# A change to a kernel

A Trainium2 kernel in raw Bass. Each change is traced through the code before it is run; then its result is given, and at the end why.

## The inputs

From the reference program:

~~~python
D_MODEL = 1024
BATCH = 1
SEQ = 256
DEPTH = 2
RET_HEADS = 4
RET_HEAD_DIM = D_MODEL // 8
D_RET = RET_HEADS * RET_HEAD_DIM
RET_CHUNK = 128
ROPE_BASE = 10000.0
POOL_WINDOWS = (2, 4, 8, 16)
POOL_GROUPS = 4
POOL_GROUP_DIM = D_MODEL // 8
D_POOL = POOL_GROUPS * POOL_GROUP_DIM
POOL_OUT_GROUP_DIM = D_MODEL // POOL_GROUPS
D_CONV = D_MODEL // 2
CONV_WIDTH = 31
D_FF = 2816
N_BRANCHES = 3
EPS = 1e-6
D_IN = 4 * D_RET + D_POOL + 2 * D_CONV + N_BRANCHES * D_MODEL
kernel_name = "hybrid_retention_pool_conformer_macaron"
_drawn_inputs = setup_inputs
def setup_inputs(seed: int = 0) -> dict:
    key = jax.random.key(seed)
    ks = jax.random.split(key, 24)
    f32 = jnp.float32
    L, D = DEPTH, D_MODEL
    def nrm(k, shape, scale):
        return jax.random.normal(k, shape, f32) * scale
    def gain(k, shape):
        return 1.0 + 0.05 * jax.random.normal(k, shape, f32)
    return {
        "x": jax.random.normal(ks[0], (BATCH, SEQ, D), f32),
        "positions": jnp.broadcast_to(jnp.arange(SEQ, dtype=jnp.int32)[None, :], (BATCH, SEQ)),
        "norm_ffn1": gain(ks[1], (L, D)),
        "w_ffn1_in": nrm(ks[2], (L, D, 2 * D_FF), D ** -0.5),
        "w_ffn1_out": nrm(ks[3], (L, D_FF, D), D_FF ** -0.5),
        "norm_mix": gain(ks[4], (L, D)),
        "w_in": nrm(ks[5], (L, D, D_IN), D ** -0.5),
        "gate_bias": nrm(ks[6], (L, N_BRANCHES * D), 0.02),
        "w_ret_out": nrm(ks[7], (L, D_RET, D), D_RET ** -0.5),
        "w_pool": nrm(ks[8], (L, POOL_GROUPS, POOL_GROUP_DIM, POOL_OUT_GROUP_DIM), POOL_GROUP_DIM ** -0.5),
        "pool_scale": gain(ks[9], (L, D)),
        "conv_w": nrm(ks[10], (L, CONV_WIDTH, D_CONV), CONV_WIDTH ** -0.5),
        "conv_b": nrm(ks[11], (L, D_CONV), 0.02),
        "conv_ln_g": gain(ks[12], (L, D_CONV)),
        "conv_ln_b": nrm(ks[13], (L, D_CONV), 0.02),
        "w_conv_out": nrm(ks[14], (L, D_CONV, D), D_CONV ** -0.5),
        "w_out": nrm(ks[15], (L, D, D), D ** -0.5),
        "norm_ffn2": gain(ks[16], (L, D)),
        "w_ffn2_in": nrm(ks[17], (L, D, 2 * D_FF), D ** -0.5),
        "w_ffn2_out": nrm(ks[18], (L, D_FF, D), D_FF ** -0.5),
        "norm_final": gain(ks[19], (D,)),
    }
def setup_inputs(seed=0):
    import zlib
    import numpy as np
    out = dict(_drawn_inputs(seed))
    spreads = {}
    factors = {'gate_bias': 8.0, 'conv_b': 3.251, 'conv_ln_b': 7.02}
    for name, (base, spread) in spreads.items():
        noise = np.random.default_rng([zlib.crc32(name.encode()), seed]).standard_normal(out[name].shape)
        drawn = base * np.exp(spread * noise) if base else spread * noise
        out[name] = __import__('jax').numpy.asarray(drawn.astype(out[name].dtype))
    for name, factor in factors.items():
        out[name] = (out[name] * factor).astype(out[name].dtype)
    return out
~~~

## The kernel

This version passes the check below. Parts that the changes do not touch are left out, as marked.

~~~python
from contextlib import ExitStack
import concourse.bass as bass
import numpy as np
from concourse import mybir
ALU = mybir.AluOpType
ACT = mybir.ActivationFunctionType
F32 = mybir.dt.float32
F32R = mybir.dt.float32r
BF16 = mybir.dt.bfloat16
I32 = mybir.dt.int32
U8 = mybir.dt.uint8
P = 128
L = 2
D = 1024
S = 256
T = S // P
KT = D // P
F = 2816
FT = F // P
FB = F // 256
HEADS, DH = 4, 128
GROUPS = 4
CH = 4
TAPS = 31
PAD = TAPS - 1
NB = 512
EPS = 1e-6
ROPE_BASE = 10000.0
WINDOWS = (2, 4, 8, 16)
OUT_CHUNKS = [list(range(4)), [4, 5]] + [list(range(k, k + 4)) for k in range(6, FT, 4)]
FFN_CHUNKS = FB + len(OUT_CHUNKS)
MIX = FFN_CHUNKS
# ... lines 33 to 35 left out
CHUNKS = FFN2 + FFN_CHUNKS
HALVES = 2 * CHUNKS
ALL_HALVES = L * HALVES
HALF_AT = 2048
HALF = P * HALF_AT
W_IN_BLOCK = {M_A: 5, M_B: 6, M_Q: 0, M_K: 1, M_V: 2, M_G: 3, M_P: 4, M_GATE_POOL: 9,
              M_GATE_POOL + 1: 10, M_GATE_RET: 7, M_GATE_RET + 1: 8, M_GATE_CONV: 11,
              M_GATE_CONV + 1: 12}
POOLED, RET, CONV = 0, 1, 2
GATE_OF = {POOLED: 1, RET: 0, CONV: 2}
M_GATE = [M_GATE_POOL, M_GATE_RET, M_GATE_CONV]
M_BRANCH = [M_POOL, M_RET, M_CONV]
RAWS = 7
HIGHS = 5
HALF_SIZE = dict.fromkeys(range(CHUNKS), 2048)
HALF_SIZE[FB + 1] = HALF_SIZE[FFN2 + FB + 1] = 1024
HALF_SIZE[M_POOL] = 512
IN_BANK = {g: g % 2 for g in range(FB)}
# ... lines 54 to 56 left out
def out_bank(n):
    return 1 - n
PAR_GAIN = {0: 0, 1: KT, 3: 2 * KT}
PAR_CONV_W = 3 * KT
PAR_CONV_B = PAR_CONV_W + CH * TAPS
PAR_LN_G = PAR_CONV_B + CH
PAR_LN_B = PAR_LN_G + CH
PARAMS = PAR_LN_B + CH
TWO_PI_PARTS = []
# ... lines 66 to 71 left out
ANGLES_READY = 1 + T + 2 + len(TWO_PI_PARTS) + 1
ROUND = 1.5 * 2.0 ** 23
PI_BELOW = 3.1415925
NORM_AT = {0: 0, 1: 1, 3: 2}
ADDS_BEFORE = {0: CHUNKS - 1, 1: MIX - 1, 3: FFN2 - 1}
def trunk(nc, x_in, positions, weights_in, gate_bias, pool_scale, norm_final, params, ident_in,
          inv_freq_in, decay_in, band_in, out):
    with ExitStack() as ctx:
        def sb(name, shape, dt=F32):
            return ctx.enter_context(nc.sbuf_tensor(name, shape, dt))
        def sem(name):
            return ctx.enter_context(nc.semaphore(name))
# ... lines 84 to 92 left out
        band = sb("band", [P, GROUPS, S + P])
# ... lines 94 to 119 left out
        def place(name, shape, dt=F32):
            t = nc.alloc_sbuf_tensor_at(name, shape, dt, offset=end[0])
            end[0] += 4 * int(np.prod(shape[1:]))
            return t
        raw = place("raw", [P, RAWS, HALF_AT])
# ... lines 125 to 138 left out
        pin = place("pin", [P, T, NB])
# ... lines 140 to 151 left out
        acc = ctx.enter_context(nc.psum_tensor("acc", [P, T, 2, NB], F32))
        tr = ctx.enter_context(nc.psum_tensor("tr", [P, 2, NB], F32))
        ret = ctx.enter_context(nc.psum_tensor("ret", [P, T, NB], F32))
        x_landed = [[sem(f"x_landed{t}{c}") for c in (0, 1)] for t in range(T)]
        ident_landed = sem("ident_landed")
        par_landed = sem("par_landed")
        pos_landed = sem("pos_landed")
        tables_landed = sem("tables_landed")
        raw_landed = [sem(f"raw_landed{i}") for i in range(RAWS)]
        first_landed = [sem(f"first_landed{i}") for i in range(6)]
        bias_landed = sem("bias_landed")
        scale_landed = sem("scale_landed")
        stored = sem("stored")
        hi_split = sem("hi_split")
        lo_split = sem("lo_split")
        first_hi = sem("first_hi")
        first_lo = sem("first_lo")
        pool_scaled = sem("pool_scaled")
        front_used = sem("front_used")
        mm_done = sem("mm_done")
        taken = [[sem(f"acc_taken{t}{b}") for b in (0, 1)] for t in range(T)]
        tr_full = sem("tr_full")
        tr_taken = [sem(f"tr_taken{b}") for b in (0, 1)]
        x_hi_ready = sem("x_hi_ready")
# ... lines 176 to 213 left out
        PRODUCT = {}
        USE_OF_BANK = {}
        TURN = {}
        uses = [[0, 0] for _ in range(T)]
        def gain(l, norm, k):
            if l == 0 and norm == 0:
                return ident_gain[:, P + k:P + k + 1]
            return par[:, l, PAR_GAIN[norm] + k:PAR_GAIN[norm] + k + 1]
        def tokens(t):
            return slice(t * P, (t + 1) * P)
        def columns(n):
            return slice(n * NB, (n + 1) * NB)
        def bank(name):
            return tr[:, TURN[name] % 2, :]
        def size(hf):
            return HALF_SIZE[hf // 2 % CHUNKS]
        def wait_half_used(e, hf):
            l, g, second = hf // HALVES, hf // 2 % CHUNKS, hf % 2
            if g == M_POOL:
                e.wait_ge(mm_done, PRODUCT[l, g, 1, second])
            elif second:
                e.wait_ge(mm_done, PRODUCT[l, g, 1, 1 if (l, g, 1, 1) in PRODUCT else 0])
            else:
                e.wait_ge(front_used, l * (CHUNKS - 1) + g + (g < M_POOL))
        def wait_product(e, l, g, t, n=0):
            e.wait_ge(mm_done, PRODUCT[l, g, t, n])
        def wait_acc_taken(e, l, g, t, n=0):
            b, before = USE_OF_BANK[l, g, t, n]
            e.wait_ge(taken[t][b], before + 1)
        def wait_tr_full(e, name):
            e.wait_ge(tr_full, TURN[name] + 1)
        def wait_tr_taken(e, name):
            e.wait_ge(tr_taken[TURN[name] % 2], TURN[name] // 2 + 1)
        block = ctx.enter_context(nc.Block())
        @block.tensor
        def _(pe):
            def done(mm, key):
                mm.then_inc(mm_done, 1)
                PRODUCT[key] = len(PRODUCT) + 1
            def wait_acc_free(l, g, t, n, b):
                before = uses[t][b]
                USE_OF_BANK[l, g, t, n] = b, before
                uses[t][b] += 1
                pe.wait_ge(taken[t][b], before)
            def wait_tr_free(name):
                k = len(TURN)
                TURN[name] = k
                pe.wait_ge(tr_taken[k % 2], k // 2)
            def product(o, lhs, rhs, first, last):
                (a_hi, a_lo), (b_hi, b_lo) = lhs, rhs
                nc.tensor.matmul(o, a_hi, b_hi, start=first, stop=False)
                nc.tensor.matmul(o, a_hi, b_lo, start=False, stop=False)
                return nc.tensor.matmul(o, a_lo, b_hi, start=False, stop=last)
            def weights(hf, a, n):
                s = slice(a, a + n)
                return w_hi[:, hf % HIGHS, s], w_lo[:, hf % RAWS, s]
            def xT(k, t):
                return xT_hi[:, k, tokens(t)], xT_lo[:, k, tokens(t)]
            def in_block(l, g, t, norm=None, mid={}):
                b = IN_BANK[g]
                wait_acc_free(l, g, t, 0, b)
                for k in range(KT):
                    hf = l * HALVES + 2 * g + k // 4
                    if t == 0 and hf < 2 and k < KT - 1:
                        pe.wait_ge(first_lo, k + 1)
                    elif t == 0 and hf == 1:
                        pe.wait_ge(lo_split, 1)
                    elif t == 0 and k % 4 == 0:
                        pe.wait_ge(lo_split, hf)
                    if norm is not None and k % 4 == 0:
                        wait_tr_taken(pe, ("x", l, norm, t, k // 4))
                    mm = product(acc[:, t, b, :], xT(k, t), weights(hf, k % 4 * NB, NB),
                                 k == 0, k == KT - 1)
                    if t == 1 and k == 3:
                        mm.then_inc(front_used, 1)
                    if k == KT - 1:
                        done(mm, (l, g, t, 0))
                    if k in mid:
                        mid[k]()
            def wide(l, g, use, t, lhs, ks, first, last, mid={}):
                m = len(ks) // 2
                for n in (0, 1):
                    b = out_bank(n)
                    if first:
                        wait_acc_free(l, use, t, n, b)
                    for i, k in enumerate(ks):
                        hf = l * HALVES + 2 * g + i // m
                        if t == 0 and n == 0 and i % m == 0:
                            pe.wait_ge(lo_split, hf)
                        mm = product(acc[:, t, b, :], lhs(k, t),
                                     weights(hf, i % m * D + n * NB, NB),
                                     first and i == 0, last and i == len(ks) - 1)
                        if t == 1 and n == 1 and i == m - 1:
                            mm.then_inc(front_used, 1)
                        if i == len(ks) - 1 and (last or t == n == 1):
                            done(mm, (l, g, t, n if last else 0))
                        if (n, i) in mid:
                            mid[n, i]()
            def transpose4(name, sources):
                wait_tr_free(name)
                for i, s in enumerate(sources):
                    mm = nc.tensor.transpose(bank(name)[:, i * P:(i + 1) * P], s, ident)
                mm.then_inc(tr_full, 1)
            def turn_x(l, norm, t, c):
                if l == 0 and norm == 0:
                    pe.wait_ge(x_landed[t][c], 16)
                elif norm == 0:
                    wait_acc_taken(pe, l - 1, FFN2 + FB, t, c)
                else:
                    wait_acc_taken(pe, l, FB if norm == 1 else M_OUT, t, c)
                transpose4(("x", l, norm, t, c),
                           [x[:, t, (4 * c + i) * P:(4 * c + i + 1) * P] for i in range(4)])
            def turn_merged(l, t, c):
                pe.wait_ge(merged_all, l * 4 + 2 * t + c + 1)
                transpose4(("m", l, t, c), [merged[:, t, c, i * P:(i + 1) * P] for i in range(4)])
            def turn_h(l, f, b):
                for t in range(T):
                    wait_acc_taken(pe, l, f * FFN2 + b, t)
                transpose4(("h", l, f, b),
                           [h[:, t, c * P:(c + 1) * P] for c in (0, 1) for t in range(T)])
            def turn_u(l, t):
                pe.wait_ge(u_ready, l * T + t + 1)
                transpose4(("u", l, t), [ua[:, t, c * P:(c + 1) * P] for c in range(CH)])
            def turn_qk(l, i, t):
                pe.wait_ge(rot_ready, l * 2 * T + i * T + t + 1)
                transpose4(("qk"[i], l, t), [qk[:, i, t, c * P:(c + 1) * P] for c in range(HEADS)])
            def turn_ret(l, t):
                pe.wait_ge(ret_ready, l * T + t + 1)
                transpose4(("ret", l, t), [ua[:, t, c * P:(c + 1) * P] for c in range(HEADS)])
            def turn_y(l, t):
                pe.wait_ge(conv_step, (l + 1) * CH * TAPS)
                transpose4(("y", l, t), [y[:, c, tokens(t)] for c in range(CH)])
# ... lines 346 to 348 left out
                transpose4(("yn", l, i), [pin[:, t, (2 * i + c) * P:(2 * i + c + 1) * P]
                                          for c in (0, 1) for t in range(T)])
            def hT(k, t):
                return hT_hi[:, k, tokens(t)], hT_lo[:, k, tokens(t)]
            def ffn(l, f, after):
                g0, norm = f * FFN2, 3 * f
                in_block(l, g0, 0, norm, {3: lambda: turn_x(l, norm, 1, 0),
                                          5: lambda: turn_x(l, norm, 1, 1)} if l + f == 0 else
                         {1: lambda: turn_x(l, norm, 1, 0), 4: lambda: turn_x(l, norm, 1, 1)})
                in_block(l, g0, 1, norm)
                for b in range(1, FB):
                    in_block(l, g0 + b, 0)
                    turn_h(l, f, b - 1)
                    in_block(l, g0 + b, 1)
                final = len(OUT_CHUNKS) - 1
                for i, ks in enumerate(OUT_CHUNKS):
                    g = g0 + FB + i
                    if i:
                        wait_tr_taken(pe, ("h", l, f, ks[-1] // 2))
                        wait_tr_taken(pe, ("h", l, f, ks[-1] // 2 - 1))
                    else:
                        wait_tr_taken(pe, ("h", l, f, 1))
                        wait_tr_taken(pe, ("h", l, f, 0))
                    mid = {}
                    if i == final and after:
                        mid = {(0, 0): lambda: turn_x(*after, 0, 0),
                               (0, 2): lambda: turn_x(*after, 0, 1)}
                    wide(l, g, g0 + FB, 0, hT, ks, i == 0, i == final)
                    if i == 0:
                        turn_h(l, f, FB - 1)
                    wide(l, g, g0 + FB, 1, hT, ks, i == 0, i == final, mid)
            def side(k, t):
                return sideT_hi[:, k, tokens(t)], sideT_lo[:, k, tokens(t)]
            def pooled(l, i):
# ... lines 383 to 386 left out
                    wait_acc_taken(pe, l, M_P, t)
                wait_tr_free(name)
                for c in (0, 1):
                    grp = 2 * i + c
                    s = slice(grp * P, (grp + 1) * P)
                    o = bank(name)[:, c * S:(c + 1) * S]
                    nc.tensor.matmul(o, pin[:, 0, s], band[:, grp, 0:S], start=True, stop=False)
                    mm = nc.tensor.matmul(o[:, P:S], pin[:, 1, s], band[:, grp, S:S + P],
                                          start=False, stop=True)
                mm.then_inc(tr_full, 1)
            def scores(l, hd):
                name = ("scores", l, hd)
                wait_tr_taken(pe, ("k", l, 0))
                wait_tr_taken(pe, ("k", l, 1))
                wait_tr_free(name)
                nc.tensor.matmul(bank(name)[:, 0:S], qkT[:, 1, hd, 0:P], qkT[:, 0, hd, :],
                                 start=True, stop=True)
                nc.tensor.matmul(bank(name)[:, S:S + P], qkT[:, 1, hd, P:S], qkT[:, 0, hd, P:S],
                                 start=True, stop=True).then_inc(tr_full, 1)
            def inner(l, hd):
                wait_tr_taken(pe, ("scores", l, hd))
# ... lines 408 to 414 left out
                nc.tensor.matmul(ret[:, 1, s], st[:, hd % 2, S:S + P], v[:, 1, s],
                                 start=False, stop=True).then_inc(inner_done, 1)
            def pool_product(l):
                for t in range(T):
                    for n in (0, 1):
# ... lines 420 to 422 left out
                        if t == 0:
                            pe.wait_ge(lo_split, hf)
                        wait_tr_taken(pe, ("pooled", l, n))
                        for grp in (2 * n, 2 * n + 1):
# ... lines 427 to 430 left out
            def mixer(l):
                in_block(l, M_A, 0, 1, {1: lambda: turn_x(l, 1, 1, 0),
                                        4: lambda: turn_x(l, 1, 1, 1)})
                in_block(l, M_A, 1, 1)
                in_block(l, M_B, 0)
                in_block(l, M_B, 1, mid={3: lambda: turn_u(l, 0)})
                in_block(l, M_Q, 0, mid={3: lambda: turn_u(l, 1)})
                in_block(l, M_Q, 1)
                in_block(l, M_K, 0)
                in_block(l, M_K, 1)
                in_block(l, M_V, 0)
                in_block(l, M_V, 1, mid={3: lambda: turn_qk(l, 0, 0)})
                in_block(l, M_G, 0, mid={3: lambda: turn_qk(l, 0, 1)})
                in_block(l, M_G, 1, mid={3: lambda: turn_qk(l, 1, 0)})
                in_block(l, M_P, 0, mid={3: lambda: turn_qk(l, 1, 1)})
                in_block(l, M_P, 1, mid={3: lambda: scores(l, 0), 5: lambda: scores(l, 1)})
                in_block(l, M_GATE_POOL, 0, mid={3: lambda: inner(l, 0), 4: lambda: inner(l, 1),
                                                 5: lambda: pooled(l, 0),
                                                 7: lambda: pooled(l, 1)})
                in_block(l, M_GATE_POOL, 1, mid={3: lambda: scores(l, 2), 5: lambda: scores(l, 3)})
                in_block(l, M_GATE_POOL + 1, 0, mid={3: lambda: inner(l, 2),
                                                     5: lambda: inner(l, 3)})
                in_block(l, M_GATE_POOL + 1, 1)
                pool_product(l)
                in_block(l, M_GATE_RET, 0, mid={3: lambda: turn_ret(l, 0),
                                                6: lambda: turn_ret(l, 1)})
                in_block(l, M_GATE_RET, 1)
                in_block(l, M_GATE_RET + 1, 0)
                in_block(l, M_GATE_RET + 1, 1)
                for t in range(T):
                    wait_tr_taken(pe, ("ret", l, t))
                    wide(l, M_RET, M_RET, t, side, range(4), True, True)
                in_block(l, M_GATE_CONV, 0)
                in_block(l, M_GATE_CONV, 1, mid={5: lambda: turn_y(l, 0), 7: lambda: turn_y(l, 1)})
                in_block(l, M_GATE_CONV + 1, 0)
                in_block(l, M_GATE_CONV + 1, 1, mid={2: lambda: turn_yn(l, 0),
                                                     3: lambda: turn_yn(l, 1)})
                pe.wait_ge(conv_lo_ready, l * 2 + 2)
                wide(l, M_CONV, M_CONV, 0, side, range(4), True, True)
                wide(l, M_CONV, M_CONV, 1, side, range(4), True, True,
                     {(0, 1): lambda: turn_merged(l, 0, 0), (1, 1): lambda: turn_merged(l, 0, 1)})
                wait_tr_taken(pe, ("m", l, 0, 0))
                wide(l, M_OUT, M_OUT, 0, xT, range(4), True, False,
                     {(0, 2): lambda: turn_merged(l, 1, 0), (1, 1): lambda: turn_merged(l, 1, 1)})
                wait_tr_taken(pe, ("m", l, 1, 0))
                wide(l, M_OUT, M_OUT, 1, xT, range(4), True, False)
                wait_tr_taken(pe, ("m", l, 0, 1))
                wide(l, M_OUT + 1, M_OUT, 0, xT, range(4, 8), False, True)
                wait_tr_taken(pe, ("m", l, 1, 1))
                wide(l, M_OUT + 1, M_OUT, 1, xT, range(4, 8), False, True,
                     {(0, 0): lambda: turn_x(l, 3, 0, 0), (0, 2): lambda: turn_x(l, 3, 0, 1)})
            def keep_busy(n):
                warm = scale_row[:].bitcast(BF16)
                for _ in range(n):
                    nc.tensor.matmul(ret[:, 0, :], warm[:, 0:P], warm[:, 0:NB], start=True, stop=True)
            pe.wait_ge(warm_set, 1)
            keep_busy(6)
            pe.wait_ge(ident_landed, 16)
            turn_x(0, 0, 0, 0)
            keep_busy(2)
            turn_x(0, 0, 0, 1)
            keep_busy(6)
            for l in range(L):
                ffn(l, 0, (l, 1))
                mixer(l)
                ffn(l, 1, (l + 1, 0) if l + 1 < L else None)
        @block.sync
        def _(sp):
            def x_part(t, c):
                return x_in.rearrange("a (t p) d -> p (a t) d", p=P)[:, t, columns(c)]
            def half_in(hf):
                return weights_in[hf * HALF:(hf + 1) * HALF].rearrange("(p n) -> p n", p=P)
            sp.dma_start(x[:, 0, columns(0)], x_part(0, 0)).then_inc(x_landed[0][0], 16)
            for i in range(4):
                sp.dma_start(raw[:, 0, columns(i)], half_in(0)[:, columns(i)]
                             ).then_inc(first_landed[i], 16)
            for i in (0, 1):
                s = slice(i * D, (i + 1) * D)
                sp.dma_start(raw[:, 1, s], half_in(1)[:, s]).then_inc(first_landed[4 + i], 16)
            for c in (0, 1):
                sp.dma_start(x[:, 1, columns(c)], x_part(1, c)).then_inc(x_landed[1][c], 16)
            for hf in range(2, ALL_HALVES):
                if hf >= RAWS:
                    wait_half_used(sp, hf - RAWS)
                n = size(hf)
                sp.dma_start(raw[:, hf % RAWS, 0:n], half_in(hf)[:, 0:n]
                             ).then_inc(raw_landed[hf % RAWS], 16)
            for t in range(T):
                sp.wait_ge(out_ready[1], t + 1)
                sp.dma_start(out.rearrange("a (t p) d -> p (a t) d", p=P)[:, t, columns(1)],
                             weighted[:, t, columns(1)]).then_inc(stored, 16)
            sp.wait_ge(stored, 16 * 2 * T)
        @block.scalar
        def _(act):
            def x_part(t, c):
                return x_in.rearrange("a (t p) d -> p (a t) d", p=P)[:, t, columns(c)]
            act.dma_start(ident_gain[:, 0:P + KT], ident_in).then_inc(ident_landed, 16)
            act.dma_start(x[:, 0, columns(1)], x_part(0, 1)).then_inc(x_landed[0][1], 16)
            nc.scalar.preload_act_table_set("silu_and_others")
            def cast(hf):
                if hf >= ALL_HALVES:
                    return
                n = size(hf)
                act.wait_ge(raw_landed[hf % RAWS], 16 * (hf // RAWS + (hf % RAWS > 1)))
                if hf // 2 % CHUNKS == M_POOL:
                    act.wait_ge(pool_scaled, 2 * (hf // HALVES) + hf % 2 + 1)
                if hf >= HIGHS:
                    wait_half_used(act, hf - HIGHS)
                nc.scalar.copy(w_hi[:, hf % HIGHS, 0:n], raw[:, hf % RAWS, 0:n]
                               ).then_inc(hi_split, 1)
            def cast_first(i):
                hf, s = i // 4, columns(i % 4)
                if i < 4:
                    act.wait_ge(first_landed[i], 16)
                elif i % 2 == 0:
                    act.wait_ge(first_landed[2 + i // 2], 16)
                nc.scalar.copy(w_hi[:, hf, s], raw[:, hf, s]
                               ).then_inc(first_hi if i < 7 else hi_split, 1)
            def x_high(l, norm, t, c):
                wait_tr_full(act, ("x", l, norm, t, c))
                for i in range(4):
                    k = 4 * c + i
                    nc.scalar.activation(xT_hi[:, k, tokens(t)],
                                         bank(("x", l, norm, t, c))[:, i * P:(i + 1) * P],
                                         ACT.Copy, scale=gain(l, norm, k)
                                         ).then_inc(x_hi_ready, 1)
            def square(l, norm, t):
                for c in (0, 1):
                    if l == 0 and norm == 0:
                        act.wait_ge(x_landed[t][c], 16)
                    elif norm == 0:
                        wait_acc_taken(act, l - 1, FFN2 + FB, t, c)
                    else:
                        wait_acc_taken(act, l, FB if norm == 1 else M_OUT, t, c)
                at = l * 6 + 2 * NORM_AT[norm] + t
                if at:
                    act.wait_ge(meansq_ready, at)
                nc.scalar.activation(squares[:], x[:, t, :], ACT.Square, scale=D ** -0.5,
                                     accum_out=meansq[:, t:t + 1]).then_inc(meansq_ready, 1)
# ... lines 570 to 578 left out
                else:
                    wait_acc_taken(act, l, g - 1, t)
                wait_product(act, l, g, t)
                nc.scalar.activation(silu_gate[:, t, :], acc[:, t, IN_BANK[g], 0:256],
                                     ACT.Silu, scale=rs[:, t:t + 1]).then_inc(silu_ready, 1)
            def begin(l, norm, g):
                x_high(l, norm, 1, 0)
                x_high(l, norm, 1, 1)
                if l == 0 and norm == 0:
                    square(l, norm, 0)
                    for hf in (2, 3):
                        cast(hf)
                cast(l * HALVES + 2 * g + 4)
                square(l, norm, 1)
            def finish(l, norm, hf):
                cast(hf)
                x_high(l, norm, 0, 0)
                x_high(l, norm, 0, 1)
                square(l, norm, 0)
                cast(hf + 1)
            def ffn(l, f, after):
                g0 = f * FFN2
                for b in range(FB):
                    hf = l * HALVES + 2 * (g0 + b) + 4
                    if b == 0:
                        begin(l, 3 * f, g0)
                    else:
                        silu(l, f, b - 1, 1)
                        cast(hf)
                    silu(l, f, b, 0)
                    if b:
                        h_high(l, f, b - 1)
                    cast(hf + 1)
                for i in range(len(OUT_CHUNKS) - 1):
                    hf = l * HALVES + 2 * (g0 + FB + i) + 4
                    if i == 0:
                        silu(l, f, FB - 1, 1)
                    cast(hf)
                    if i == 0:
                        h_high(l, f, FB - 1)
                    cast(hf + 1)
                if after:
                    if l == f == 0:
                        act.wait_ge(par_landed, 16)
                    finish(*after, l * HALVES + 2 * (g0 + FFN_CHUNKS - 1) + 4)
            def take(l, g, t, dst, func=ACT.Copy, scale=None):
                wait_product(act, l, g, t)
                b = IN_BANK[g]
# ... lines 627 to 642 left out
            def gate_tanh(l, br, n, t):
                wait_acc_taken(act, l, M_GATE[br] + n, t)
                z = gates[:, t, columns(n)]
                nc.scalar.activation(z, z, ACT.Tanh, scale=0.5).then_inc(gate_ready, 1)
            def side_high(name, s, k):
                wait_tr_full(act, name)
                nc.scalar.copy(s, bank(name).rearrange("p (k n) -> p k n", k=k)
                               ).then_inc(side_hi_ready, 1)
# ... lines 651 to 686 left out
                def ahead(g):
                    return l * HALVES + 2 * g + 4
# ... lines 689 to 764 left out
                merged_high(l, 1, 0)
                cast(ahead(M_OUT))
                merged_high(l, 1, 1)
                cast(ahead(M_OUT) + 1)
                finish(l, 3, ahead(M_OUT + 1))
            act.wait_ge(ident_landed, 16)
            x_high(0, 0, 0, 0)
            act.dma_start(par[:], params.rearrange("l p n -> p l n")).then_inc(par_landed, 16)
            cast_first(0)
            cast_first(1)
            x_high(0, 0, 0, 1)
            for i in range(2, 8):
                cast_first(i)
            for l in range(L):
                ffn(l, 0, (l, 1))
                if l == 0:
                    act.wait_ge(setup_dve, ANGLES_READY)
                    nc.scalar.activation(sin[:, :, 0, :], cos[:], ACT.Sin).then_inc(setup_act, 1)
                    nc.scalar.activation(sin[:, :, 1, :], cos[:], ACT.Sin, scale=0.5
# ... lines 784 to 786 left out
            for t in range(T):
# ... lines 788 to 797 left out
                act.dma_start(out.rearrange("a (t p) d -> p (a t) d", p=P)[:, t, columns(0)],
                              weighted[:, t, columns(0)]).then_inc(stored, 16)
        @block.vector
        def _(dve):
            nc.vector.memset(scale_row[:, 0:NB // 2], 0.0).then_inc(warm_set, 1)
            for i, value in enumerate((-0.5, EPS, 0.5, 1.0 / DH, -1.0)):
                nc.vector.memset(small[:, i:i + 1], value).then_inc(constants_set, 1)
            x_high_count = [0]
            def sub(hf):
                if hf >= ALL_HALVES:
                    return
                n = size(hf)
                dve.wait_ge(hi_split, hf)
                nc.vector.tensor_tensor(w_lo[:, hf % RAWS, 0:n], raw[:, hf % RAWS, 0:n],
                                        w_hi[:, hf % HIGHS, 0:n].bitcast(F32),
                                        ALU.subtract).then_inc(lo_split, 1)
            def sub_first(i):
                hf, s = i // 4, columns(i % 4)
                if i < 7:
                    dve.wait_ge(first_hi, i + 1)
                else:
                    dve.wait_ge(hi_split, 1)
                nc.vector.tensor_tensor(w_lo[:, hf, s], raw[:, hf, s], w_hi[:, hf, s].bitcast(F32),
                                        ALU.subtract).then_inc(first_lo if i < 7 else lo_split, 1)
            def add_x(l, g, use, t, n, half):
                wait_product(dve, l, g, t, n)
                xs = x[:, t, columns(n)]
                b = USE_OF_BANK[l, use, t, n][0]
                nc.vector.scalar_tensor_tensor(xs, acc[:, t, b, :], 0.5 if half else 1.0, xs,
                                               ALU.mult, ALU.add).then_inc(taken[t][b], 1)
            def add_next(l, norm, t, n):
                if l == 0 and norm == 0:
                    return
                if norm == 0:
                    add_x(l - 1, CHUNKS - 1, FFN2 + FB, t, n, True)
                elif norm == 1:
                    add_x(l, MIX - 1, FB, t, n, True)
                else:
                    add_x(l, FFN2 - 1, M_OUT, t, n, False)
            def x_low(l, norm, t, c):
                name = ("x", l, norm, t, c)
                x_high_count[0] += 4
                dve.wait_ge(x_hi_ready, x_high_count[0])
                for i in range(4):
                    k = 4 * c + i
                    a = nc.vector.scalar_tensor_tensor(
                        xT_lo[:, k, tokens(t)], bank(name)[:, i * P:(i + 1) * P],
                        gain(l, norm, k), xT_hi[:, k, tokens(t)].bitcast(F32),
                        ALU.mult, ALU.subtract)
                a.then_inc(tr_taken[TURN[name] % 2], 1)
            def h_low(l, f, b):
                name = ("h", l, f, b)
                dve.wait_ge(hT_hi_ready, (2 * l + f) * FB + b + 1)
                nc.vector.tensor_tensor(hT_lo[:, 2 * b:2 * b + 2, :],
                                        bank(name).rearrange("p (k n) -> p k n", k=2),
                                        hT_hi[:, 2 * b:2 * b + 2, :].bitcast(F32),
                                        ALU.subtract).then_inc(tr_taken[TURN[name] % 2], 1)
            def hidden(l, f, b, t):
                g = f * FFN2 + b
                if b:
                    wait_tr_full(dve, ("h", l, f, b - 1))
                dve.wait_ge(silu_ready, 2 * FB * (2 * l + f) + 2 * b + t + 1)
                nc.vector.scalar_tensor_tensor(h[:, t, :], acc[:, t, IN_BANK[g], 256:512],
                                               rs[:, t:t + 1], silu_gate[:, t, :],
                                               ALU.mult, ALU.mult
                                               ).then_inc(taken[t][IN_BANK[g]], 1)
            def begin(l, norm, hf=None):
                add_next(l, norm, 1, 1)
                if hf is not None:
                    sub(hf)
                x_low(l, norm, 1, 0)
                x_low(l, norm, 1, 1)
            def finish(l, norm, hf):
                sub(hf)
                add_next(l, norm, 0, 0)
                add_next(l, norm, 0, 1)
                x_low(l, norm, 0, 0)
                add_next(l, norm, 1, 0)
                x_low(l, norm, 0, 1)
            def ffn(l, f, after):
                g0 = f * FFN2
                for b in range(FB):
                    hf = l * HALVES + 2 * (g0 + b) + 4
                    if b == 0:
                        begin(l, 3 * f, hf - 2 if l + f else None)
                        if l == f == 0:
                            sub(2)
                    else:
                        hidden(l, f, b - 1, 1)
                    sub(hf - 1)
                    sub(hf)
                    hidden(l, f, b, 0)
                    if b:
                        h_low(l, f, b - 1)
                for i in range(len(OUT_CHUNKS) - 1):
                    hf = l * HALVES + 2 * (g0 + FB + i) + 4
                    if i == 0:
                        hidden(l, f, FB - 1, 1)
                    sub(hf - 1)
                    sub(hf)
                    if i == 0:
                        h_low(l, f, FB - 1)
                    if i == 2 and l == 0 and f == 0:
                        angles()
                if after:
                    if l == f == 0:
                        dve.wait_ge(par_landed, 16)
                    finish(*after, l * HALVES + 2 * (g0 + FFN_CHUNKS - 1) + 3)
            setup = [0]
            def link(instruction):
                instruction.then_inc(setup_dve, 1)
                setup[0] += 1
                dve.wait_ge(setup_dve, setup[0])
# ... lines 911 to 1053 left out
            def ln_stat(l, t):
                name = ("y", l, t)
                wait_tr_full(dve, name)
                nc.vector.bn_stats(ln_stats[:, t, :], bank(name)).then_inc(ln_stats_ready, 1)
            def ln_mean(l, t):
                dve.wait_ge(ln_stats_ready, l * T + t + 1)
                nc.vector.bn_aggr(ln_mean_var[:, t, :], ln_stats[:, t, :]
                                  ).then_inc(ln_mean_ready, 1)
# ... lines 1062 to 1069 left out
                def subs(g):
                    sub(l * HALVES + 2 * g + 3)
                    sub(l * HALVES + 2 * g + 4)
# ... lines 1073 to 1154 left out
                merged_low(l, 1, 0)
                sub(l * HALVES + 2 * M_CONV + 4)
                merged_low(l, 1, 1)
                subs(M_OUT)
                finish(l, 3, l * HALVES + 2 * (M_OUT + 1) + 3)
            dve.wait_ge(ident_landed, 16)
            x_low(0, 0, 0, 0)
            sub_first(0)
            sub_first(1)
            x_low(0, 0, 0, 1)
            for i in range(2, 8):
                sub_first(i)
            for l in range(L):
                ffn(l, 0, (l, 1))
                mixer(l)
                ffn(l, 1, (l + 1, 0) if l + 1 < L else None)
            dve.wait_ge(bias_landed, 48 * L + 16)
            for t in range(T):
# ... lines 1173 to 1203 left out
            def wait_gates_done(l, br):
                for t in range(T):
                    wait_acc_taken(pool, l, M_GATE[br], t)
                    wait_acc_taken(pool, l, M_GATE[br] + 1, t)
            def mixer(l):
                if l:
                    wait_gates_done(l - 1, CONV)
                    pool.wait_ge(pool_scaled, 2 * l)
                load_bias(l, POOLED)
                if l == 0:
                    wait_product(pool, 0, 0, 0)
                pool.dma_start(scale_row[:], pool_scale.rearrange("l (o n) -> l o n", o=1)[l]
                               .broadcast_to([P, D])).then_inc(scale_landed, 16)
                norm_factor(l, 1)
                pool.wait_ge(head_sumsq_ready, (l + 1) * T * HEADS)
                flat = [a[:].rearrange("p t h -> p (t h)")
                        for a in (head_sumsq, head_meansq, head_meansq_eps, head_rs)]
                nc.gpsimd.tensor_tensor(flat[1], flat[0], small[:, 3:4].broadcast_to([P, 8]),
                                        ALU.mult).then_inc(head_meansq_ready, 1)
                pool.wait_ge(head_meansq_ready, l + 1)
                nc.gpsimd.tensor_tensor(flat[2], flat[1], small[:, 1:2].broadcast_to([P, 8]),
                                        ALU.add).then_inc(head_eps_added, 1)
                pool.wait_ge(head_eps_added, l + 1)
                nc.gpsimd.tensor_tensor(flat[3], flat[2], small[:, 0:1].broadcast_to([P, 8]),
                                        ALU.pow).then_inc(head_rs_ready, 1)
                wait_gates_done(l, POOLED)
                load_bias(l, RET)
                wait_gates_done(l, RET)
                load_bias(l, CONV)
                for t in range(T):
                    pool.wait_ge(ln_mean_ready, l * T + t + 1)
                    nc.gpsimd.tensor_tensor(ln_var[:, t:t + 1], ln_mean_var[:, t, 1:2],
                                            small[:, 1:2], ALU.add).then_inc(ln_var_ready, 1)
                    pool.wait_ge(ln_var_ready, l * T + t + 1)
                    nc.gpsimd.tensor_tensor(ln_rstd[:, t:t + 1], ln_var[:, t:t + 1],
                                            small[:, 0:1], ALU.pow).then_inc(ln_rstd_ready, 1)
                    nc.gpsimd.tensor_tensor(ln_minus[:, t:t + 1], ln_mean_var[:, t, 0:1],
                                            small[:, 4:5], ALU.mult).then_inc(ln_negated, 1)
                    pool.wait_ge(ln_rstd_ready, l * T + t + 1)
                    pool.wait_ge(ln_negated, l * T + t + 1)
                    nc.gpsimd.tensor_tensor(ln_shift[:, t:t + 1], ln_minus[:, t:t + 1],
                                            ln_rstd[:, t:t + 1], ALU.mult
                                            ).then_inc(ln_shift_ready, 1)
# ... lines 1247 to 1270 left out
def decay_table():
    log_gamma = np.log1p(-(2.0 ** (-5.0 - np.arange(HEADS))))
    diff = np.arange(S)[None, :] - np.arange(P)[:, None]
    d = np.exp(log_gamma[None, :, None] * np.maximum(diff, 0)[:, None, :])
    return np.where(diff[:, None, :] >= 0, d * DH ** -0.5, 0.0).astype(np.float32)
# ... lines 1276 to 1283 left out
def inv_freq_table():
    half = DH // 2
    f = np.float32(ROPE_BASE) ** (-np.arange(half, dtype=np.float32) / np.float32(half))
    return np.ascontiguousarray(np.broadcast_to(f.astype(np.float32), (P, half)))
def in_order_of_use(w):
    stream = np.zeros((L, HALVES, P, 2048), np.float32)
    def put(g, tiles):
        m = tiles.shape[1] // 2
        for half in (0, 1):
            part = tiles[:, half * m:(half + 1) * m].transpose(0, 2, 1, 3).reshape(L, P, -1)
            stream[:, 2 * g + half, :, :part.shape[2]] = part
    for g0, n in ((0, "1"), (FFN2, "2")):
# ... lines 1296 to 1309 left out
def kernel(**inputs):
# ... lines 1311 to 1317 left out
    def by_feature(name):
        a = np.asarray(inputs[name])
        return a.reshape(L, -1, P).transpose(0, 2, 1)
# ... lines 1321 to 1331 left out
    aps = [nc.dram_tensor(f"in_{name}", a.shape, mybir.dt.from_np(a.dtype),
                          kind="ExternalInput").ap() for name, a in arrays.items()]
    out = nc.dram_tensor("out", [1, S, D], F32, kind="ExternalOutput").ap()
# ... lines 1335 to 1338 left out
~~~

## The check

Each version is built for the chip and then run in the instruction-level simulator with its race detector on. The run must end, and the outputs must be finite and agree with the reference within bounds. A version can fail by a data race, a semaphore race, a deadlock, NaN or inf, wrong values, a read of memory that it has not written, or a refusal by the build. The simulator fills memory that was never written with NaN and refuses most reads of bytes that still belong to an earlier tile.

## Change 1, to the kernel above

~~~diff
--- before.py
+++ after.py
@@ -158,7 +158,7 @@
         pos_landed = sem("pos_landed")
         tables_landed = sem("tables_landed")
         raw_landed = [sem(f"raw_landed{i}") for i in range(RAWS)]
-        first_landed = [sem(f"first_landed{i}") for i in range(6)]
+        first_landed = [sem(f"first_landed{i}") for i in range(8)]
         bias_landed = sem("bias_landed")
         scale_landed = sem("scale_landed")
         stored = sem("stored")
@@ -166,6 +166,7 @@
         lo_split = sem("lo_split")
         first_hi = sem("first_hi")
         first_lo = sem("first_lo")
+        first_x_lo = sem("first_x_lo")
         pool_scaled = sem("pool_scaled")
         front_used = sem("front_used")
         mm_done = sem("mm_done")
@@ -274,11 +275,7 @@
                 wait_acc_free(l, g, t, 0, b)
                 for k in range(KT):
                     hf = l * HALVES + 2 * g + k // 4
-                    if t == 0 and hf < 2 and k < KT - 1:
-                        pe.wait_ge(first_lo, k + 1)
-                    elif t == 0 and hf == 1:
-                        pe.wait_ge(lo_split, 1)
-                    elif t == 0 and k % 4 == 0:
+                    if t == 0 and k % 4 == 0:
                         pe.wait_ge(lo_split, hf)
                     if norm is not None and k % 4 == 0:
                         wait_tr_taken(pe, ("x", l, norm, t, k // 4))
@@ -290,6 +287,29 @@
                         done(mm, (l, g, t, 0))
                     if k in mid:
                         mid[k]()
+            def first_block():
+                b = IN_BANK[0]
+                for t in range(T):
+                    wait_acc_free(0, 0, t, 0, b)
+                for half in (0, 1):
+                    for t in range(T):
+                        for k in range(4 * half, 4 * half + 4):
+                            if t == 0 and k < KT - 1:
+                                pe.wait_ge(first_lo, k + 1)
+                            elif t == 0:
+                                pe.wait_ge(lo_split, 1)
+                            if t == half == 0 and k < 3:
+                                pe.wait_ge(first_x_lo, k + 1)
+                            elif t == half == 0 or k == 4 * half:
+                                wait_tr_taken(pe, ("x", 0, 0, t, half))
+                            mm = product(acc[:, t, b, :], xT(k, t), weights(half, k % 4 * NB, NB),
+                                         k == 0, k == KT - 1)
+                            if t == 1 and k == 3:
+                                mm.then_inc(front_used, 1)
+                            if k == KT - 1:
+                                done(mm, (0, 0, t, 0))
+                        if half == 0:
+                            turn_x(0, 0, t, 1)
             def wide(l, g, use, t, lhs, ks, first, last, mid={}):
                 m = len(ks) // 2
                 for n in (0, 1):
@@ -352,10 +372,12 @@
                 return hT_hi[:, k, tokens(t)], hT_lo[:, k, tokens(t)]
             def ffn(l, f, after):
                 g0, norm = f * FFN2, 3 * f
-                in_block(l, g0, 0, norm, {3: lambda: turn_x(l, norm, 1, 0),
-                                          5: lambda: turn_x(l, norm, 1, 1)} if l + f == 0 else
-                         {1: lambda: turn_x(l, norm, 1, 0), 4: lambda: turn_x(l, norm, 1, 1)})
-                in_block(l, g0, 1, norm)
+                if l == f == 0:
+                    first_block()
+                else:
+                    in_block(l, g0, 0, norm, {1: lambda: turn_x(l, norm, 1, 0),
+                                              4: lambda: turn_x(l, norm, 1, 1)})
+                    in_block(l, g0, 1, norm)
                 for b in range(1, FB):
                     in_block(l, g0 + b, 0)
                     turn_h(l, f, b - 1)
@@ -390,9 +412,13 @@
                     grp = 2 * i + c
                     s = slice(grp * P, (grp + 1) * P)
                     o = bank(name)[:, c * S:(c + 1) * S]
-                    nc.tensor.matmul(o, pin[:, 0, s], band[:, grp, 0:S], start=True, stop=False)
-                    mm = nc.tensor.matmul(o[:, P:S], pin[:, 1, s], band[:, grp, S:S + P],
-                                          start=False, stop=True)
+                    reach = P + max(WINDOWS)
+                    nc.tensor.matmul(o[:, P:S], pin[:, 1, s], band[:, grp, S:S + P],
+                                     start=True, stop=False)
+                    nc.tensor.matmul(o[:, P:reach], pin[:, 0, s], band[:, grp, P:reach],
+                                     start=False, stop=True)
+                    mm = nc.tensor.matmul(o[:, 0:P], pin[:, 0, s], band[:, grp, 0:P],
+                                          start=True, stop=True)
                 mm.then_inc(tr_full, 1)
             def scores(l, hd):
                 name = ("scores", l, hd)
@@ -487,9 +513,8 @@
             keep_busy(6)
             pe.wait_ge(ident_landed, 16)
             turn_x(0, 0, 0, 0)
-            keep_busy(2)
-            turn_x(0, 0, 0, 1)
-            keep_busy(6)
+            keep_busy(4)
+            turn_x(0, 0, 1, 0)
             for l in range(L):
                 ffn(l, 0, (l, 1))
                 mixer(l)
@@ -500,15 +525,23 @@
                 return x_in.rearrange("a (t p) d -> p (a t) d", p=P)[:, t, columns(c)]
             def half_in(hf):
                 return weights_in[hf * HALF:(hf + 1) * HALF].rearrange("(p n) -> p n", p=P)
-            sp.dma_start(x[:, 0, columns(0)], x_part(0, 0)).then_inc(x_landed[0][0], 16)
-            for i in range(4):
-                sp.dma_start(raw[:, 0, columns(i)], half_in(0)[:, columns(i)]
+            def load_x(t, c):
+                sp.dma_start(x[:, t, columns(c)], x_part(t, c)).then_inc(x_landed[t][c], 16)
+            def load_quarter(i):
+                sp.dma_start(raw[:, i // 4, columns(i % 4)], half_in(i // 4)[:, columns(i % 4)]
                              ).then_inc(first_landed[i], 16)
-            for i in (0, 1):
-                s = slice(i * D, (i + 1) * D)
-                sp.dma_start(raw[:, 1, s], half_in(1)[:, s]).then_inc(first_landed[4 + i], 16)
-            for c in (0, 1):
-                sp.dma_start(x[:, 1, columns(c)], x_part(1, c)).then_inc(x_landed[1][c], 16)
+            load_x(0, 0)
+            load_quarter(0)
+            load_quarter(1)
+            load_x(1, 0)
+            load_quarter(2)
+            load_quarter(3)
+            load_x(0, 1)
+            load_quarter(4)
+            load_quarter(5)
+            load_x(1, 1)
+            load_quarter(6)
+            load_quarter(7)
             for hf in range(2, ALL_HALVES):
                 if hf >= RAWS:
                     wait_half_used(sp, hf - RAWS)
@@ -522,10 +555,7 @@
             sp.wait_ge(stored, 16 * 2 * T)
         @block.scalar
         def _(act):
-            def x_part(t, c):
-                return x_in.rearrange("a (t p) d -> p (a t) d", p=P)[:, t, columns(c)]
             act.dma_start(ident_gain[:, 0:P + KT], ident_in).then_inc(ident_landed, 16)
-            act.dma_start(x[:, 0, columns(1)], x_part(0, 1)).then_inc(x_landed[0][1], 16)
             nc.scalar.preload_act_table_set("silu_and_others")
             def cast(hf):
                 if hf >= ALL_HALVES:
@@ -540,15 +570,12 @@
                                ).then_inc(hi_split, 1)
             def cast_first(i):
                 hf, s = i // 4, columns(i % 4)
-                if i < 4:
-                    act.wait_ge(first_landed[i], 16)
-                elif i % 2 == 0:
-                    act.wait_ge(first_landed[2 + i // 2], 16)
+                act.wait_ge(first_landed[i], 16)
                 nc.scalar.copy(w_hi[:, hf, s], raw[:, hf, s]
                                ).then_inc(first_hi if i < 7 else hi_split, 1)
-            def x_high(l, norm, t, c):
+            def x_high(l, norm, t, c, parts=range(4)):
                 wait_tr_full(act, ("x", l, norm, t, c))
-                for i in range(4):
+                for i in parts:
                     k = 4 * c + i
                     nc.scalar.activation(xT_hi[:, k, tokens(t)],
                                          bank(("x", l, norm, t, c))[:, i * P:(i + 1) * P],
@@ -582,12 +609,13 @@
                 nc.scalar.activation(silu_gate[:, t, :], acc[:, t, IN_BANK[g], 0:256],
                                      ACT.Silu, scale=rs[:, t:t + 1]).then_inc(silu_ready, 1)
             def begin(l, norm, g):
-                x_high(l, norm, 1, 0)
-                x_high(l, norm, 1, 1)
                 if l == 0 and norm == 0:
                     square(l, norm, 0)
                     for hf in (2, 3):
                         cast(hf)
+                else:
+                    x_high(l, norm, 1, 0)
+                    x_high(l, norm, 1, 1)
                 cast(l * HALVES + 2 * g + 4)
                 square(l, norm, 1)
             def finish(l, norm, hf):
@@ -768,13 +796,17 @@
                 cast(ahead(M_OUT) + 1)
                 finish(l, 3, ahead(M_OUT + 1))
             act.wait_ge(ident_landed, 16)
-            x_high(0, 0, 0, 0)
+            for i in range(4):
+                x_high(0, 0, 0, 0, [i])
+                cast_first(i)
+            x_high(0, 0, 1, 0)
+            x_high(0, 0, 0, 1)
+            cast_first(4)
+            cast_first(5)
+            x_high(0, 0, 1, 1)
+            cast_first(6)
+            cast_first(7)
             act.dma_start(par[:], params.rearrange("l p n -> p l n")).then_inc(par_landed, 16)
-            cast_first(0)
-            cast_first(1)
-            x_high(0, 0, 0, 1)
-            for i in range(2, 8):
-                cast_first(i)
             for l in range(L):
                 ffn(l, 0, (l, 1))
                 if l == 0:
@@ -834,17 +866,17 @@
                     add_x(l, MIX - 1, FB, t, n, True)
                 else:
                     add_x(l, FFN2 - 1, M_OUT, t, n, False)
-            def x_low(l, norm, t, c):
+            def x_low(l, norm, t, c, parts=range(4)):
                 name = ("x", l, norm, t, c)
-                x_high_count[0] += 4
+                x_high_count[0] += len(parts)
                 dve.wait_ge(x_hi_ready, x_high_count[0])
-                for i in range(4):
+                for i in parts:
                     k = 4 * c + i
                     a = nc.vector.scalar_tensor_tensor(
                         xT_lo[:, k, tokens(t)], bank(name)[:, i * P:(i + 1) * P],
                         gain(l, norm, k), xT_hi[:, k, tokens(t)].bitcast(F32),
                         ALU.mult, ALU.subtract)
-                a.then_inc(tr_taken[TURN[name] % 2], 1)
+                a.then_inc(tr_taken[TURN[name] % 2] if i == 3 else first_x_lo, 1)
             def h_low(l, f, b):
                 name = ("h", l, f, b)
                 dve.wait_ge(hT_hi_ready, (2 * l + f) * FB + b + 1)
@@ -861,10 +893,11 @@
                                                rs[:, t:t + 1], silu_gate[:, t, :],
                                                ALU.mult, ALU.mult
                                                ).then_inc(taken[t][IN_BANK[g]], 1)
-            def begin(l, norm, hf=None):
+            def begin(l, norm, hf):
+                if l == norm == 0:
+                    return
                 add_next(l, norm, 1, 1)
-                if hf is not None:
-                    sub(hf)
+                sub(hf)
                 x_low(l, norm, 1, 0)
                 x_low(l, norm, 1, 1)
             def finish(l, norm, hf):
@@ -879,7 +912,7 @@
                 for b in range(FB):
                     hf = l * HALVES + 2 * (g0 + b) + 4
                     if b == 0:
-                        begin(l, 3 * f, hf - 2 if l + f else None)
+                        begin(l, 3 * f, hf - 2)
                         if l == f == 0:
                             sub(2)
                     else:
@@ -1158,12 +1191,16 @@
                 subs(M_OUT)
                 finish(l, 3, l * HALVES + 2 * (M_OUT + 1) + 3)
             dve.wait_ge(ident_landed, 16)
-            x_low(0, 0, 0, 0)
-            sub_first(0)
-            sub_first(1)
+            for i in range(4):
+                x_low(0, 0, 0, 0, [i])
+                sub_first(i)
+            x_low(0, 0, 1, 0)
             x_low(0, 0, 0, 1)
-            for i in range(2, 8):
-                sub_first(i)
+            sub_first(4)
+            sub_first(5)
+            x_low(0, 0, 1, 1)
+            sub_first(6)
+            sub_first(7)
             for l in range(L):
                 ffn(l, 0, (l, 1))
                 mixer(l)
~~~

### Trace

1. The diff, in order.
- `first_landed` grows from 6 to 8 semaphores; `first_x_lo` is new.
- `in_block` loses its special waits for `hf < 2`.
- `first_block` is new: acc banks (0,b) and (1,b) interleaved, with two transposes inside.
- `ffn` calls it for l = f = 0.
- `pooled` splits its products into P:S, P:144 and 0:P, with three matmuls per group.
- The PE prologue turns (0,0) and then (1,0) of x, with `keep_busy(4)`.
- SP loads eight weight quarters and all four x parts; ACT loses its x load.
- `cast_first` waits on one semaphore per quarter.
- `x_high` and `x_low` take `parts`; both `begin` functions skip the first x work.
- The ACT and DVE prologues alternate single x parts with quarters 0 to 3.

2. Loads. `load_quarter(i)` fills `raw[:, i // 4, columns(i % 4)]` and increments `first_landed[i]`, and `cast_first(i)` waits for 16 on it. i = 0, 3, 4 and 7 address slots 0, 0, 1 and 1, columns 0, 1536, 0 and 1536. Each x part has one load and its own `x_landed[t][c]`; `turn_x` and `square` wait for it. Bulk loads start at hf 2 as before. Every byte has a writer and a wait.

3. Are the turns consistent? PE numbers them (0,0)=0, (1,0)=1, (0,1)=2, (1,1)=3. Turn 2 waits `tr_taken[0] >= 1` and turn 3 waits `tr_taken[1] >= 1`. ACT and DVE consume (0,0), (1,0), (0,1), (1,1), so `tr_full` 1 to 4 matches. `x_hi_ready` is waited at 1, 2, 3, 4, 8, 12, 16, the same order in which ACT increments. The next turn, h block 0, is number 4 and waits `tr_taken[0] >= 2`, given by turn 2. The numbering holds.

4. Can PE read an x low part too soon? With parts [0], [1], [2] the increment goes to `first_x_lo`, and with [3] to `tr_taken[0]`; a full range ends at i = 3. PE waits `first_x_lo` 1, 2, 3 for k = 0, 1, 2, and `tr_taken[0] >= 1` for k = 3. For t = 1 k = 0 it waits `tr_taken[1] >= 1`; in half 1 it waits 2 on each. Weights: k = 0..6 wait `first_lo >= k + 1`, k = 7 waits `lo_split >= 1`, all at t = 0 before the t = 1 reads. Closed.

5. Accounting in `first_block`. Each t starts at k = 0 in its own bank and ends at k = 7. Transposes go to `tr`, so no clear of written-bits touches the open groups. `front_used` becomes 1 at t = 1, k = 3, the last use of half 0. `done` gives products 1 and 2 for t = 0 and 1, after all reads of half 1. Slot reuse by `wait_half_used` keeps its meaning.

6. Is there a cycle? ACT's `x_high(0, 0, 0, 1)` needs turn 2, which follows PE's four t = 0 products; those need casts and subs 0 to 3 and the x parts, all earlier on ACT and DVE. Turn 3 follows t = 1 half 0, which needs `x_low(0, 0, 1, 0)`, also earlier. Quarters 4 to 7 are needed only after turn 3. `cast_first(7)` gives `hi_split` 1 and `cast(2)` gives 2 for `sub(2)`. No cycle.

7. `pooled`. Band columns 0:S carry the first 128 tokens into 256 outputs. With windows of at most 16, source 127 reaches token 142 at most, below 144, if the band is causal; `band_table` is left out. P:S is started, then P:144 accumulates where the bits were just set, then 0:P starts. That start clears the bits of the bank, not its data, as the Trainium skill's PSUM page states. Nothing accumulates afterwards on P:S, and c = 1 starts afresh on its own columns. All 256 columns are written. The values hold.

8. `par` is now loaded after the first casts. First-norm gains come from `ident_gain`, and both users of `par` wait `par_landed`. `square` on ACT waits both x parts. Closed by those waits.

9. Do ACT and DVE still take turns on the `tr` bank? Before the change, `x_low` added 4 to its count and waited for it, so all four ACT reads of the bank preceded the first DVE read. Now ACT issues x_high [0], cast_first(0), x_high [1]. DVE's x_low [0] waits only `x_hi_ready >= 1` and reads `bank(name)[:, 0:P]`. x_high [1] reads `bank(name)[:, P:2P]`, same bank 0, all four quadrants. ACT's stream between them holds only `act.wait_ge(first_landed[0], 16)` and the copy; none depends on DVE. So x_low [0] and x_high [1] are unordered. The same holds for x_low [1] with x_high [2], and x_low [2] with x_high [3]. Only x_low [3] is behind all ACT reads.

10. Does that matter, as both only read? The Trainium skill's PSUM page says that ScalarE and VectorE on one bank and quadrant at once raise `PSUM_COLLISION`, reads against reads included and disjoint columns too, and that colliding readers mostly get wrong data. Its rule is to guard by bank and quadrant. A 512-column cast usually separates the two in time, but that is timing, not order: DVE can lag, and ACT is not held. The remaining x parts use the full wait: `x_low(0, 0, 1, 0)` waits 8, and turn 2 on bank 0 follows `tr_taken[0] >= 1`.

11. Three semaphores are added; the full count cannot be formed from the printed lines. No new buffer is placed.

12. Weighing. Values, counts and progress all close. One fault remains: unordered ACT and DVE accesses to `tr` bank 0 in the first turn of x. Whether the detector counts two reads of one PSUM bank is the uncertainty; if it does not, nothing else found stops the run. The forecast is a PSUM bank conflict, met at the start of the kernel.

Verdict before the run: it fails with a data race (chance of passing: 38 in 100).

### Result

The version failed with a data race.

~~~text
PsumBankConflict: PSUM bank conflict (core 0): DVE READ(tr) and the earlier Activation READ(tr) both use PSUM bank 4, partitions 0-31, and nothing orders them: the earlier instruction is Activation instruction #6 and engine DVE is only synchronized with Activation instructions through #2.
Prior Instruction I-6644 : ACT Activation wait:S[tr_full]>=1 out=[dt.float32r@xT_hi_set+512:[[2048, 128], [1, 128]]] in=[dt.float32@tr_set+256:[[1024, 128], [1, 128]], 0, dt.float32@ident_gain_set+130:[[160, 128], [1, 1]], 0] func=ActivationFunctionType.Copy  update:S[x_hi_ready]++1
Current Instruction I-8025 : DVE TensorScalarPtr wait:S[x_hi_ready]>=1 out=[dt.float32r@xT_lo_set:[[2048, 128], [1, 128]]] in=[dt.float32@tr_set:[[1024, 128], [1, 128]], dt.float32@ident_gain_set+128:[[160, 128], [1, 1]], dt.float32@xT_hi_set:[[2048, 128], [1, 128]]] op0=AluOpType.mult reverse0=False op1=AluOpType.subtract reverse1=False apply_transpose=False is_tensor_scalar_addr=False is_scalar_tensor_tensor=True is_tensor_tensor_scan=False negate_second_output=False  update:S[first_x_lo]++1
~~~

## Trying a fix

Step 9 found it. DVE's `x_low` [0] reads `tr` columns 0:P after only `x_hi_ready >= 1`; the prior instruction is `x_high` [1], reading at offset 256 with only `tr_full >= 1`. ACT must wait for each `first_x_lo` count before its next part.

~~~diff
--- before.py
+++ after.py
@@ -798,4 +798,6 @@
             act.wait_ge(ident_landed, 16)
             for i in range(4):
+                if i:
+                    act.wait_ge(first_x_lo, i)
                 x_high(0, 0, 0, 0, [i])
                 cast_first(i)
~~~

ACT part i now follows DVE part i - 1, and DVE part i already follows ACT part i, so all eight reads form one chain. Turn 2 covers part 3. Each DVE part needs only earlier casts, so no cycle arises, and each next `first_x_lo` increment follows ACT's wait. No semaphore or buffer is added. The remaining risk is a hidden fault, chiefly in `pooled`, whose band table is left out. Chance of passing: 88 in 100.

The patched version passed the check.

The run confirms that alternating the reads closes the reported conflict; nothing was run on a chip. The patch cures the fault and keeps the interleaved prologue, but gives up overlap of a DVE part with ACT's next part. "x_high [1]" is wrong: gain offset 130 = 128 + 2 names `x_high` [2]. "Must" is too strong: DVE's first part could wait for all four ACT reads. "Needs only earlier casts" omits `x_hi_ready`.

## Why change 1 failed

The rule that decides the case is the bank conflict in the Trainium skill's PSUM page: ScalarE and VectorE must not be on one bank and quadrant at once, reads against reads and disjoint columns included. Before change 1, `x_low` added 4 to its count and waited for it, so every ACT read of the bank came first. On a chip the page gives an error and mostly wrong read data when such reads overlap; that overlap was not run.

The trace in hindsight. The forecast was right, and by the true cause. Steps 9 and 10 decided it.

Step 9 is false in "ACT's stream between them holds only `act.wait_ge(first_landed[0], 16)` and the copy". The second `x_high` call also issues `wait_tr_full`. That wait is already met by turn 0 and orders nothing against DVE. The step names adjacent pairs; the reported pair is part 0 on DVE with part 2 on ACT, which is unordered for the same reason.

The first result settles the doubt in step 12: the detector does count two reads. Step 7 rested on the left-out `band_table`; the patched version keeps the three products of `pooled`, and its outputs agreed with the reference within bounds. Step 11 left the semaphore total open; the build accepted it.

Step 5 is too wide in "after all reads of half 1": product 1 comes before the t = 1 reads of half 1. Product 2, for which `wait_half_used` waits, follows them all.

To carry over. When a whole-bank hand-over between ScalarE and VectorE is cut into parts, check that every access of that bank and quadrant by one engine is still ordered with every access by the other, even if both only read and the columns are disjoint. Two ways are to let VectorE's first read wait for ScalarE's last, or to let each engine wait for the other's part in turn.
